# A change to a kernel

A Trainium2 kernel in raw Bass. Each change is traced through the code before it is run; then its result is given, and at the end why.

## The inputs

From the reference program:

~~~python
D_MODEL = 1024
BATCH = 1
SEQ = 128
DEPTH = 2
DEC_BATCH = 1
DEC_SEQ = 1024
PAST_LEN = 256
GRID_W = 64
HG_HEADS = 4
HG_DK = 64
HG_DV = 64
HG_QK = HG_HEADS * HG_DK
HG_W = HG_HEADS * HG_DV
DA_HEADS = 4
DA_DQK = 64
DA_DV = 2 * DA_DQK
DA_QK = 2 * DA_HEADS * DA_DQK
DA_W = DA_HEADS * DA_DV
HY_W = D_MODEL - HG_W - DA_W
HY_ORDER = 2
HY_SHORT = 3
HY_POS_EMB = 33
HY_HIDDEN = 64
HY_SHORT_DECAY_PCT = 0.3
HY_LONG_DECAY_PCT = 1.5
HY_TARGET = 1e-2
N_EXPERTS = 16
EC_CAPACITY_FACTOR = 2
D_FF_EXPERT = 1024
N_MOD = 6
CHUNK = 32
Q_BLOCK = 128
ROPE_BASE = 10000.0
NORM_EPS = 1e-6
IN_SIZES = (HG_QK, HG_QK, HG_QK, HG_W, HG_W, DA_QK, DA_QK, DA_W, (HY_ORDER + 1) * HY_W)
D_IN = 3 * HG_QK + 2 * HG_W + 2 * DA_QK + DA_W + (HY_ORDER + 1) * HY_W
kernel_name = 'hybrid_diffusion_step'
F32 = jnp.float32
~~~

The reference program's inputs, by name, type and shape:

~~~text
x_prompt: float32 [1, 128, 1024]
x_sample: float32 [1, 1024, 1024]
c: float32 [1, 1024]
cache_diff_k: float32 [1, 2, 4, 2, 256, 64]
cache_diff_v: float32 [1, 2, 4, 256, 128]
state_hgrn: float32 [1, 2, 2, 4, 64, 64]
c_ctx: float32 [1024]
norm_g: float32 [2, 2, 1024]
final_norm_g: float32 [1024]
w_mod: float32 [2, 1024, 6144]
b_mod: float32 [2, 6144]
w_in: float32 [2, 1024, 3584]
w_out: float32 [2, 1024, 1024]
hgrn_lb_logits: float32 [2, 2, 256]
hgrn_norm_g: float32 [2, 64]
diff_lambda: float32 [2, 4, 64]
diff_subln_g: float32 [2, 128]
hy_conv_w: float32 [2, 3, 768]
hy_conv_b: float32 [2, 768]
hy_filt_w1: float32 [2, 33, 64]
hy_filt_b1: float32 [2, 64]
hy_filt_w2: float32 [2, 64, 64]
hy_filt_b2: float32 [2, 64]
hy_filt_w3: float32 [2, 64, 1024]
hy_filt_freq: float32 [2, 2, 64]
hy_skip: float32 [2, 2, 256]
w_router: float32 [2, 1024, 16]
w_gate: float32 [2, 16, 1024, 1024]
w_up: float32 [2, 16, 1024, 1024]
w_down: float32 [2, 16, 1024, 1024]
~~~

## The kernel

This version passes the check below. Parts that the changes do not touch are left out, as marked.

~~~python
import math
from contextlib import ExitStack, contextmanager
import numpy as np
import concourse.bass as bass
from concourse import mybir
F32 = mybir.dt.float32
U32 = mybir.dt.uint32
I32 = mybir.dt.int32
ALU = mybir.AluOpType
ACT = mybir.ActivationFunctionType
AX = mybir.AxisListType
P = 128
D = 1024
KD = D // P
LAT, CTX = 1024, 128
TOK = LAT + CTX
NT = TOK // P
LT = LAT // P
DEPTH = 2
PAST = 256
# ... lines 21 to 23 left out
DQ = 64
DV = 128
HYW = 256
HID = 64
# ... lines 28 to 35 left out
TC = 384
LAM_INIT = [0.8 - 0.6 * math.exp(-0.3 * l) for l in range(DEPTH)]
class Count:
    def __init__(self, sem):
        self.sem, self.n = sem, 0
    def done(self, ins):
        self.n += 1
        ins.then_inc(self.sem, 1)
        return self.n
    def then_wait(self, engine, ins):
        self.done(ins)
        engine.wait_ge(self.sem, self.n)
@contextmanager
def stage(nc, m, *names):
    with ExitStack() as ctx:
        sems = {n: ctx.enter_context(nc.semaphore(n)) for n in names if n[:3] != "sw_"}
        sems.update({n: m.sw_sems[n] for n in names if n[:3] == "sw_"})
        with nc.Block() as block:
            yield block, sems
        soft = [n for n in names if n[:3] == "sw_"]
        if soft:
            nc.gpsimd.dma_reset()
            nc.all_engine_barrier()
        for s in sems.values():
            nc.sync.sem_clear(s)
        nc.all_engine_barrier()
def norm_to_channels(nc, m, l, n):
# ... lines 63 to 65 left out
    with stage(nc, m, *(f"x_loaded{t}" for t in range(NT)), "squared", "mean", "root", "inverse", "row_normed",
# ... lines 67 to 82 left out
        def _(act):
            def squares(a):
                for t in range(a * G, (a + 1) * G):
# ... lines 86 to 88 left out
                    nc.scalar.activation(sq[:, :], xbuf[:, t], ACT.Square,
                                         accum_out=m.ss[:, t:t + 1]).then_inc(s["squared"], 1)
                act.wait_ge(s["mean"], a + 1)
                nc.scalar.activation(m.rt[:, a * G:(a + 1) * G], m.ms[:, a * G:(a + 1) * G], ACT.Sqrt)                    .then_inc(s["root"], 1)
            def shape_h(a):
                for t in range(a * G, (a + 1) * G):
                    g = 0 if t < LT else 1
                    act.wait_ge(s["transposed"], 2 * t + 1)
                    for k in range(4):
                        at = (t % 4) * 1024 + k * P
                        last = nc.scalar.activation(m.hT[:, k, t * P:(t + 1) * P], m.ps[:, at:at + P], ACT.Identity,
                                                    bias=m.mod[:, shift + k, g:g + 1],
# ... lines 101 to 109 left out
        def _(dve):
            def inverse(a):
# ... lines 112 to 115 left out
                nc.vector.reciprocal(m.rs[:, r], m.rt[:, r]).then_inc(s["inverse"], 1)
# ... lines 117 to 166 left out
def project_and_recur(nc, m, l):
# ... lines 168 to 207 left out
    with stage(nc, m, *HG_NAMES, *PR_NAMES, *AT_NAMES) as (block, s):
        @block.sync
        def _(sp):
# ... lines 211 to 216 left out
            for d in range(2):
                for ct in range(2):
                    for hh in range(2):
                        r, cols = slice(hh * DQ, (hh + 1) * DQ), slice(hh * DQ, (hh + 1) * DQ)
                        sp.dma_start(m.S[d][r, ct, 0 if d == 0 else LT - 1, cols], m.d["state"][l, d, ct, r, :])\
                            .then_inc(s["state_loaded"], 16)
            def load_w(slot):
                if slot < len(W_ORDER):
                    sp.wait_ge(s["done"], end_of(W_ORDER[slot - 2]))
                    sp.dma_start(m.Wr[:, slot % 2], w_in_block(m, l, slot)).then_inc(s[f"w_loaded{slot % 2}"], 16)
            for slot, b in enumerate(W_ORDER):
                if b >= 11:
                    for jj in range(2):
                        i = (b - 11) * 2 + jj
                        sp.wait_ge(s["taken"], end_of(b, jj))
                        sp.dma_start(m.zhy_dram[i * P:(i + 1) * P, :], m.zstage[:, i % 2])\
                            .then_inc(s[f"hy_stored{i % 2}"], 16)
                if b in (9, 10):
                    for t in range(NT):
                        n = (b - 9) * NT + t
                        sp.wait_ge(s["taken"], end_of(b) - NT + t + 1)
# ... lines 238 to 271 left out
            for h in range(HEADS):
                sp.dma_start(m.o["k"][l, h].rearrange("m t d -> t m d"),
                             m.kout[:, h].rearrange("p (m d) -> p m d", d=DQ)).then_inc(s["kv_stored"], 16)
            sp.wait_ge(s["kv_stored"], 16 * (HEADS + 1))
        @block.gpsimd
        def _(pool):
# ... lines 278 to 282 left out
            nc.gpsimd.memset(m.X[:, :, :], 0.0).then_inc(s["cleared"], 1)
# ... lines 284 to 292 left out
        def _(pe):
            order = iter(range(len(PIECES)))
            def piece():
# ... lines 296 to 299 left out
                if p >= 2:
                    pe.wait_ge(s["taken"], p - 1)
# ... lines 302 to 309 left out
                last.then_inc(s["done"], 1)
            def turn_keys(i):
                pe.wait_ge(s["keys"], i + 1)
# ... lines 313 to 332 left out
            def level_scores(n):
# ... lines 334 to 351 left out
                last.then_inc(s["scores"], 1)
# ... lines 353 to 401 left out
            pe.wait_ge(s["taken"], len(PIECES))
# ... lines 403 to 407 left out
        def _(act):
            c = Count(s["act_step"])
            order = iter(range(len(PIECES)))
            def evict():
                p = next(order)
                slot, b, jj, q = PIECES[p]
                act.wait_ge(s["done"], p + 1)
                at, cols = (6 + p % 2) * 512, slice(q * TC, (q + 1) * TC)
# ... lines 416 to 422 left out
                elif b >= 11:
# ... lines 424 to 426 left out
                    out = m.zstage[:, i % 2, cols]
# ... lines 428 to 434 left out
                else:
                    if b == 5 and jj == 0 and q == 0:
                        act.wait_ge(s["s_stored"], 128)
                    out, scale = m.aqk[:, (b - 5) * 2 + jj, cols], DQ ** -0.5 if b < 7 else 1.0
                width = 256 if b in TOK_BLOCKS else TC
                nc.scalar.activation(out, m.ps[:, at:at + width], func, scale=scale).then_inc(s["taken"], 1)
                return p + 1
            def softplus(i, out, first):
                act.wait_ge(s["act_step"], first)
                n = c.done(nc.scalar.activation(T2[i], T2[i], ACT.Exp, scale=-1.0))
                act.wait_ge(s["act_step"], n)
                nc.scalar.activation(T2[i], T2[i], ACT.Ln, bias=1.0).then_inc(s[out], 1)
            act.wait_ge(s["dve_small"], 2)
            nc.scalar.activation(lb[:, 12:16], lb[:, 12:16], ACT.Exp, scale=-1.0).then_inc(s["act_small"], 1)
            act.wait_ge(s["act_small"], 1)
            nc.scalar.activation(lb[:, 12:16], lb[:, 12:16], ACT.Ln, bias=1.0).then_inc(s["act_small"], 1)
            act.wait_ge(s["lam_step"], 2)
            nc.scalar.activation(m.lam[:, 0:2], m.lam[:, 0:2], ACT.Exp).then_inc(s["lam_exp"], 1)
            for i in range(4):
                for _ in range(3):
                    here = evict()
                act.wait_ge(s["taken"], here)
                n = c.done(nc.scalar.activation(T2[i], f[i], ACT.Abs))
                softplus(i, "softplus_x", n)
            act.wait_ge(s["dve_small"], 7)
            for i in range(4):
                act.wait_ge(s["logsig"], i + 1)
                nc.scalar.activation(T2[i], T1[i], ACT.Abs, bias=lb[:, 32 + i:33 + i]).then_inc(s["diff"], 1)
                if i % 2:
                    evict()
            for i in range(4):
                nc.scalar.activation(f[i], T3[i], ACT.Exp, bias=lb[:, 28 + i:29 + i], scale=-1.0)\
                    .then_inc(s["keys_made"], 1)
            evict()
            for i in range(4):
                act.wait_ge(s["diff"], i + 1)
                c.done(nc.scalar.activation(T2[i], T2[i], ACT.Exp, scale=-1.0))
            evict()
            for i in range(4):
                act.wait_ge(s["act_step"], c.n - 3 + i)
                nc.scalar.activation(T2[i], T2[i], ACT.Ln, bias=1.0).then_inc(s["softplus_d"], 1)
# ... lines 476 to 479 left out
            def take(i):
                act.wait_ge(s["transposed"], i + 1)
                nc.scalar.activation(m.ke_t[:, :, i, :],
                                     m.ps[:, (i % 2) * 1536:(i % 2) * 1536 + TOK].rearrange("p (c n) -> p c n", n=P),
                                     ACT.Copy).then_inc(s["keys_taken"], 1)
            for i in range(4):
# ... lines 486 to 493 left out
                nc.scalar.activation(tiles(m.X[:, i % 2, 0:TOK]), A(i, 1 if i < 2 else 0), ACT.Exp)\
# ... lines 495 to 498 left out
                nc.scalar.activation(m.E[:, i % 2, 0:TOK], m.E[:, i % 2, 0:TOK], ACT.Exp)\
# ... lines 500 to 502 left out
            nc.scalar.activation(m.dec[:, :, :], m.A[:, :, :, P], ACT.Exp).then_inc(s["decay"], 1)
# ... lines 504 to 506 left out
            def weight(n):
# ... lines 508 to 510 left out
                if lev < len(LEVELS):
                    act.wait_ge(s["span"], ops[n])
                    nc.scalar.activation(m.E[:, n % 2, 0:TOK], m.E[:, n % 2, 0:TOK], ACT.Exp)\
                        .then_inc(s["weight"], 1)
                else:
                    act.wait_ge(s["scores"], n - 1)
                    for hh in range(2):
                        r = slice(hh * DQ, (hh + 1) * DQ)
                        last = nc.scalar.activation(
                            m.xq[r, n % 2, :, hh],
                            m.hq[r, ct].rearrange("p (c j two) -> p c j two", c=NT, two=2)[:, :, :, lev - len(LEVELS)],
                            ACT.Copy)
                    last.then_inc(s["plain"], 1)
            def take_out(ct):
                for g, c0 in enumerate(range(0, NT, 4)):
# ... lines 526 to 528 left out
                    nc.scalar.activation(m.o_sb[:, c0:c0 + nch, ct * P:(ct + 1) * P],
                                         m.ps[:, at:at + nch * P].rearrange("p (c n) -> p c n", n=P), ACT.Copy)\
# ... lines 531 to 543 left out
            act.wait_ge(s["step"], 3)
# ... lines 545 to 547 left out
            for j in range(2):
                act.wait_ge(s["k_turned"], j + 1)
                nc.scalar.activation(m.kctx[:, :, j * P:(j + 1) * P],
                                     m.ps[:, j * 512:(j + 1) * 512].rearrange("p (h n) -> p h n", n=P), ACT.Copy)\
# ... lines 552 to 554 left out
            for ct in range(2):
                act.wait_ge(s["hg_turned"], ct + 1)
                at = (1 - ct) * 1536
                nc.scalar.activation(m.oT[:, ct], m.ps[:, at:at + TOK], ACT.Copy)
            act.wait_ge(s["k_turned"], 3)
            nc.scalar.activation(m.kout[:, :, :], m.ps[:, 3072:3584].rearrange("p (h n) -> p h n", n=P), ACT.Copy)\
                .then_inc(s["k_taken"], 1)
        @block.vector
        def _(dve):
# ... lines 564 to 582 left out
            c.then_wait(dve, nc.vector.tensor_reduce(m.lam[:, 0:2], v[:, :, 0], AX.X, ALU.add))
            dve.wait_ge(s["lam_exp"], 1)
            c.then_wait(dve, nc.vector.tensor_tensor(m.lam[:, 2:3], m.lam[:, 1:2], m.lam[:, 0:1], ALU.subtract))
            nc.vector.tensor_tensor(m.lam[:, 3:4], m.lam[:, 2:3], m.lay[:, 2:3], ALU.subtract)
# ... lines 587 to 592 left out
            for i in range(4):
                dve.wait_ge(s["diff"], i + 1)
                g.done(nc.vector.tensor_scalar(T1[i], T1[i], lb[:, 28 + i:29 + i], lb[:, 24 + i:25 + i],
# ... lines 596 to 598 left out
            for i in range(4):
                dve.wait_ge(s["softplus_d"], i + 1)
                dve.wait_ge(s["gate_step"], i + 1)
                g.done(nc.vector.tensor_tensor(m.A[:, i, :, 1:], T1[i].rearrange("p (c t) -> p c t", t=P),
# ... lines 603 to 609 left out
            for i in range(4):
# ... lines 611 to 616 left out
                wq, wk = (m.X, m.E) if i < 2 else (m.E, m.X)
# ... lines 618 to 621 left out
                nc.vector.tensor_tensor(wk[:, i % 2, 0:TOK], f[i], wk[:, i % 2, 0:TOK], ALU.mult)\
                    .then_inc(s["keys"], 1)
# ... lines 624 to 642 left out
            def operands(n):
# ... lines 644 to 649 left out
                if n >= 2:
                    dve.wait_ge(s["scores"], n - 1)
                lo, hi = halves(m.E[:, b, 0:TOK], h)
                dve.wait_ge(s["weight"], ops[n])
                xlo, xhi = halves(m.X[:, b, 0:TOK], h)
                qlo, qhi = halves(m.hq[:, ct], h)
                klo, khi = halves(f[i], h)
                keys, wk, k0, wq, q0 = (xlo, lo, klo, hi, qhi) if d == 0 else (xhi, hi, khi, lo, qlo)
                nc.vector.tensor_tensor(keys, wk, k0, ALU.mult)
                for hh in range(2):
                    r = slice(hh * DQ, (hh + 1) * DQ)
                    last = nc.vector.tensor_tensor(queries(b, hh, h), wq[r], q0[r], ALU.mult)
                last.then_inc(s["operand"], 1)
            def place(n):
                ct, d, lev = seq[n]
                dve.wait_ge(s["scores"], n + 1)
# ... lines 666 to 683 left out
            for n, pair in enumerate(steps):
                for d, ch in pair:
                    for ct in range(2):
# ... lines 687 to 689 left out
                        for hh in range(2):
                            r = slice(hh * DQ, (hh + 1) * DQ)
                            u = m.ps[r, (n * 4 + i) * DQ:(n * 4 + i + 1) * DQ]
# ... lines 693 to 706 left out
            c = Count(s["step"])
            dve.wait_ge(s["out_taken"], 6)
            c.then_wait(dve, nc.vector.tensor_tensor(m.hsq[:, :, :], m.o_sb[:, :, :], m.o_sb[:, :, :], ALU.mult))
            c.then_wait(dve, nc.vector.tensor_reduce(sm, m.hsq.rearrange("p c (h v) -> p c h v", v=DQ), AX.X, ALU.add))
            c.then_wait(dve, nc.vector.tensor_scalar(m.small[:, 0:n_rows], m.small[:, 0:n_rows], 1.0 / DQ, EPS, ALU.mult,
                                                     ALU.add))
            dve.wait_ge(s["root"], 1)
            c.then_wait(dve, nc.vector.reciprocal(m.small[:, 0:n_rows], m.small[:, 0:n_rows]))
            c.then_wait(dve, nc.vector.tensor_tensor(o4, o4, sm.unsqueeze(3).to_broadcast([P, NT, HEADS, DQ]),
                                                     ALU.mult))
            dve.wait_ge(s["g_loaded"], 16)
            c.then_wait(dve, nc.vector.tensor_tensor(o4, o4, m.hg_gain[:, :].unsqueeze(1).unsqueeze(1)
                                                     .to_broadcast([P, NT, HEADS, DQ]), ALU.mult))
            dve.wait_ge(s["taken"], end_of(4))
            nc.vector.tensor_tensor(m.o_sb[:, :, :], m.o_sb[:, :, :], m.gate[:, :, :], ALU.mult)\
                .then_inc(s["out_ready"], 1)
            dve.wait_ge(s["tables_loaded"], 32)
            t = Count(s["turned"])
            for i in range(8):
                dve.wait_ge(s["taken"], end_of(5 + i // 2, i % 2))
                x = m.aqk[:, i, 0:LAT]
                r = m.rot[:, i % 2]
                nc.vector.stream_shuffle(r, x, [(k + 16) % 32 for k in range(32)]).then_inc(s["shuffled"], 1)
                dve.wait_ge(s["shuffled"], i + 1)
                t.then_wait(dve, nc.vector.tensor_tensor(r, r, m.sin[:, :], ALU.mult))
                dve.wait_ge(s["kept"], i + 1)
                nc.vector.tensor_tensor(x, x, r, ALU.add).then_inc(s["roped"], 1)
# ... lines 734 to 746 stand in the diff
        n = nkeys(qt) // P
        return [range(a, min(a + 4, n)) for a in range(0, n, 4)]
    first_round = [0]
# ... lines 750 to 758 stand in the diff
            for n in range(4):
                sp.dma_start(m.h_f[n].rearrange("p f c -> p (f c)"), m.spectra_dram[:, n * 2048:(n + 1) * 2048])\
                    .then_inc(s["spectra_loaded"], 16)
            sp.dma_start(m.h_mid.rearrange("p n c -> p (n c)"), m.spectra_dram[:, 8192:9728])\
                .then_inc(s["spectra_loaded"], 16)
# ... lines 764 to 788 stand in the diff
                qt, h = jobs[n]
                g = first_round[n] + r
                if g:
                    pe.wait_ge(s["taken"], g)
                if r < 2:
                    pe.wait_ge(s["combined"], 2 * n + (r if qt < LT else 1) + 1)
                for k, j in enumerate(rounds(qt)[r]):
                    last = nc.tensor.transpose(m.ps[:, 3072 + k * P:3072 + (k + 1) * P],
                                               m.prob[:, n % 2, 0, j * P:(j + 1) * P], m.ident[:, :])
                last.then_inc(s["turned"], 1)
            def values(n, r):
                if n < 0 or n >= NJ or r >= len(rounds(jobs[n][0])):
                    return
                qt, h = jobs[n]
                pe.wait_ge(s["taken"], first_round[n] + r + 1)
                if n and r == 0:
                    pe.wait_ge(s["row_out"], n)
                nk = nkeys(qt) // P
                for j in rounds(qt)[r]:
                    if qt == LT:
                        v = m.av[:, LT, h * DV:(h + 1) * DV]
                    elif j < LT:
                        v = m.av[:, j, h * DV:(h + 1) * DV]
                    else:
                        v = m.vctx[:, j - LT, h, :]
                    last = nc.tensor.matmul(m.ps[:, 3584:3584 + DV], m.aT[:, n % 2, j, :], v, start=(j == 0),
# ... lines 815 to 825 stand in the diff
                values(n - 1, 1)
                values(n - 1, 2)
                turn(n, 0)
        @block.vector
        def _(dve):
            c = Count(s["ratio"])
            st = Count(s["step"])
# ... lines 833 to 859 stand in the diff
                                                   ALU.mult, ALU.add).then_inc(s["combined"], 1)
            maxima(0)
            for n in range(NJ):
                maxima(n + 1)
# ... lines 864 to 883 stand in the diff
                js = rounds(jobs[n][0])[r]
                act.wait_ge(s["turned"], first_round[n] + r + 1)
                if n >= 2 and r == 0:
                    act.wait_ge(s["valued"], n - 1)
                nc.scalar.activation(m.aT[:, n % 2, js[0]:js[-1] + 1, :].rearrange("p a b -> p (a b)"),
                                     m.ps[:, 3072:3072 + len(js) * P], ACT.Copy).then_inc(s["taken"], 1)
            def out(n):
                if n < 0:
                    return
                qt, h = jobs[n]
# ... lines 894 to 906 stand in the diff
PI_BELOW = 3.1415925
def spectrum_outputs():
    lat = [("lat", n, ft) for n in (0, 1, 3, 2) for ft in range(4)]
    return [("ctx", 0, 0), ("ctx", 1, 0), ("alt", 1, 0)] + lat[:4] + [("alt", 0, 0)] + lat[4:]
SPECTRA = spectrum_outputs()
MOD_AFTER = {4: 5, 6: 6, 9: 7, 11: 8, 14: 9, 16: 10, 18: 11}
FOLD_ORDER = [LT] + list(range(LT))
def modulate_and_filter(nc, m, l):
    NBUF, PC = 5, 512
    HB = NMOD * D // PC
    G = KD // 4
    with stage(nc, m, *(f"w_loaded{b}" for b in range(NBUF)), "w_used", "mod_small", "cond_ready", "rows_kept", "turned", "step",
               "small_loaded", "decay_loaded", "biased", "hidden", "argued", "reduced", "sine", "taps_done", "taps",
               "magnitude", "mag_used", "folded", "unfolded", "table", "norm", "unit0", "unit1", "unit2", "unit3",
               "spectrum", "taken", "edge", "f_stored") as (block, s):
        @block.sync
        def _(sp):
# ... lines 924 to 936 left out
            for i, u in enumerate((0, 1, 2, 3)):
# ... lines 938 to 944 left out
            for i, u in enumerate((6, 7)):
# ... lines 946 to 949 left out
            for i, u in enumerate((4, 5)):
# ... lines 951 to 962 left out
        def _(pe):
# ... lines 964 to 1014 left out
            for o, (kind, n, ft) in enumerate(SPECTRA):
                if o >= 4:
                    pe.wait_ge(s["taken"], o - 3)
                bank = slice((o % 4) * 512, (o % 4 + 1) * 512)
# ... lines 1019 to 1030 left out
                else:
                    part, par = divmod(n, 2)
                    slot = 0 if n in (0, 3) else 2
                    if ft == 0:
                        for i in range(2):
                            pe.wait_ge(s[f"unit{slot + i}"], 16 if n < 2 else 32)
                        if part == 0:
# ... lines 1038 to 1040 left out
                    for jt in range(4):
                        src = m.fold[:, 4 * par + jt, :] if part == 0 else m.hf[:, 4 * par + jt, 512:1024]
# ... lines 1043 to 1049 left out
        def _(act):
            def keep(b):
# ... lines 1052 to 1054 left out
                nc.scalar.activation(m.mod_rows[:, b % 2, :], m.ps[:, 3072:3584], ACT.Copy)\
                    .then_inc(s["rows_kept"], 1)
            act.wait_ge(s["biased"], 1)
            for layer in range(2):
                act.wait_ge(s["hidden"], layer + 1)
                nc.scalar.activation(m.hy_a[0:HID, :], m.ps[0:HID, 0:TOK], ACT.Identity,
                                     bias=m.hy_bf[0:HID, layer:layer + 1], scale=m.hy_bf[0:HID, 2 + layer:3 + layer])\
# ... lines 1062 to 1075 left out
        def _(dve):
            c = Count(s["step"])
# ... lines 1078 to 1100 left out
            c.done(nc.vector.memset(m.hf[0:1, LT, 512:1024], 0.0))
            c.done(nc.vector.memset(m.hf[0:1, 0, 512:1024], 0.0))
            dve.wait_ge(s["step"], c.n)
# ... lines 1104 to 1114 left out
            for src, rn, length in ((2560, m.hy_rn[:, 1, :], CTX), (2048, m.hy_rn[:, 0, :], LAT / 2)):
                c.then_wait(dve, nc.vector.reciprocal(rn, m.ps[:, src:src + 512]))
                c.done(nc.vector.tensor_scalar(rn, rn, 1.0 / length, None, ALU.mult))
            for t in range(2, LT):
                fold(t)
            dve.wait_ge(s["step"], c.n)
            def take(o):
                kind, n, ft = SPECTRA[o]
                dve.wait_ge(s["spectrum"], o + 1)
                bank = slice((o % 4) * 512, (o % 4 + 1) * 512)
                if kind == "alt":
                    out = m.f_mid[0:1, 0, :] if n == 0 else m.f_nyq[0:1, :]
                    nc.vector.scalar_tensor_tensor(out, m.ps[0:1, bank], 0.5, m.hy_rn[0:1, n, :], ALU.mult, ALU.mult)\
                        .then_inc(s["taken"], 1)
                else:
                    out = m.f_lat[:, n, ft, :] if kind == "lat" else m.f_ctx[:, n, :]
                    nc.vector.tensor_tensor(out, m.ps[:, bank], m.hy_rn[:, 0 if kind == "lat" else 1, :], ALU.mult)\
                        .then_inc(s["taken"], 1)
            take(0)
            take(1)
            dve.wait_ge(s["taken"], 2)
            nc.vector.memset(m.f_ctx[0:1, 1, :], 0.0)
            c.then_wait(dve, nc.vector.tensor_copy(m.f_nyq[:, :], m.f_ctx[:, 0, :]))
            c.done(nc.vector.tensor_scalar(m.f_ctx[0:1, 0, :], m.f_ctx[0:1, 0, :], 0.5, None, ALU.mult))
# ... lines 1139 to 1145 left out
            dve.wait_ge(s["taken"], 4)
            c.then_wait(dve, nc.vector.tensor_copy(m.f_mid[:, 0, :], m.f_lat[:, 0, 0, :]))
            c.done(nc.vector.tensor_scalar(m.f_lat[0:1, 0, 0, :], m.f_lat[0:1, 0, 0, :], 0.5, None, ALU.mult))
            for o in range(7, 12):
                take(o)
            dve.wait_ge(s["taken"], 9)
            for n in (1, 2):
                c.done(nc.vector.tensor_copy(m.f_mid[:, n, :], m.f_lat[:, 1, 0, :]))
            dve.wait_ge(s["step"], c.n)
            c.done(nc.vector.tensor_scalar(m.f_lat[0:1, 1, 0, :], m.f_lat[0:1, 1, 0, :], 0.5, None, ALU.mult))
            for o in range(12, 16):
                take(o)
            dve.wait_ge(s["taken"], 13)
            for n, sign in ((1, 0.5), (2, -0.5)):
                c.done(nc.vector.tensor_scalar(m.f_mid[0:1, n, :], m.f_lat[0:1, 3, 0, :], sign, None, ALU.mult))
            dve.wait_ge(s["step"], c.n)
            dve.wait_ge(s["taken"], 16)
# ... lines 1163 to 1165 left out
            dve.wait_ge(s["taken"], 20)
# ... lines 1167 to 1181 left out
def hyena_and_finish(nc, m, l):
# ... lines 1183 to 1196 left out
    with stage(nc, m, *(f"unit{u}" for u in range(8)), *(f"inv{u}" for u in range(8)), *(f"z{j}" for j in range(6)),
# ... lines 1198 to 1336 left out
        def _(act):
# ... lines 1338 to 1373 left out
            nc.scalar.activation(m.hu[:, LT, :], m.ps[:, 7 * 512 + 256:8 * 512], ACT.Copy).then_inc(s["hu_ctx"], 1)
            take(1)
        @block.vector
        def _(dve):
# ... lines 1378 to 1394 left out
            def finish_attention():
                c = Count(s["row_step"])
                dve.wait_ge(s["square"], 1)
                c.then_wait(dve, nc.vector.tensor_reduce(sm, sq4, AX.X, ALU.add))
# ... lines 1399 to 1402 left out
                c.then_wait(dve, nc.vector.reciprocal(m.small[:, 0:n_rows], m.small[:, 0:n_rows]))
# ... lines 1404 to 1406 left out
            def products(order, ct):
                n = 2 * order + ct
                cols = slice(order * HYW + ct * P, order * HYW + (ct + 1) * P)
# ... lines 1410 to 1449 left out
            def ctx_products(order):
                cols = slice(order * HYW, (order + 1) * HYW)
# ... lines 1452 to 1456 left out
                q.then_wait(dve, nc.vector.tensor_tensor(tmp, ui, m.c_f[:, 1, cols], ALU.mult))
                q.done(nc.vector.tensor_tensor(m.c_yr[:, :], m.c_yr[:, :], tmp, ALU.subtract))
                q.then_wait(dve, nc.vector.tensor_tensor(m.c_yi[:, :], ur, m.c_f[:, 1, cols], ALU.mult))
                q.then_wait(dve, nc.vector.tensor_tensor(tmp, ui, m.c_nyq[:, cols], ALU.mult))
# ... lines 1461 to 1492 left out
def gate_rows(nc, m, block_engines, s, which):
    dve, pe = block_engines
    col = (3 * which + 2) * KD
# ... lines 1496 to 1511 left out
def project_out_and_norm(nc, m, l):
    shift, scale = 3 * KD, 4 * KD
    with stage(nc, m, "w_loaded0", "w_loaded1", "x_loaded0", "x_loaded1", "x_loaded2", "diag", "diag_used", "rows_ready",
# ... lines 1515 to 1588 left out
        def _(dve):
# ... lines 1590 to 1600 left out
            for t in range(NT):
# ... lines 1602 to 1615 left out
                nc.vector.reciprocal(m.rs[:, t:t + 1], m.rt[:, t:t + 1]).then_inc(s["inverse"], 1)
# ... lines 1617 to 1626 left out
        def _(act):
            def shape_h(t):
                g = 0 if t < LT else 1
                act.wait_ge(s["transposed"], 2 * t + 1)
                for k in range(4):
                    at = 2048 + k * P
                    last = nc.scalar.activation(m.hT[:, k, t * P:(t + 1) * P], m.ps[:, at:at + P], ACT.Identity,
                                                bias=m.mod[:, shift + k, g:g + 1], scale=m.mod[:, scale + k, g:g + 1])
# ... lines 1635 to 1662 left out
def route_and_experts(nc, m, l):
# ... lines 1664 to 1667 left out
    with stage(nc, m, "centred", "exps", "aff", "turned", "aff_t", "found", "cast", "rev_loaded", "sel_turned", "sel_kept",
# ... lines 1669 to 1706 left out
        def _(pe):
# ... lines 1708 to 1735 left out
            def turn_rows(e, g):
# ... lines 1737 to 1744 left out
                for k in range(g * HK, (g + 1) * HK):
                    last = nc.tensor.transpose(m.ps[:, 3072 + k * P:3072 + (k + 1) * P],
                                               m.rows_l[:, e % 2, k * P:(k + 1) * P], m.ident[:, :])
# ... lines 1748 to 1750 left out
            for e in range(E):
# ... lines 1752 to 1801 left out
                for k in range(KD):
                    last = nc.tensor.transpose(m.ps[:, 2048 + k * P:2048 + (k + 1) * P], m.yT[:, k, 0:CAP_L],
                                               m.ident[:, :])
                last.then_inc(s["y_turned"], 1)
            pe.wait_ge(s["out_l"], E)
            for g in range(2):
                for k in range(KD):
                    last = nc.tensor.transpose(m.ps[:, g * D + k * P:g * D + (k + 1) * P],
                                               m.yp[:, k, g * P:(g + 1) * P], m.ident[:, :])
# ... lines 1811 to 1818 left out
        def _(act):
            act.wait_ge(s["centred"], 1)
            nc.scalar.activation(m.aff[:, :, :], m.aff[:, :, :], ACT.Exp).then_inc(s["exps"], 1)
            act.wait_ge(s["turned"], 1)
            nc.scalar.activation(m.aff_t[0:E2, 0:LAT // 2], m.ps[0:E2, 512:1024], ACT.Copy).then_inc(s["aff_t"], 1)
            nc.scalar.activation(m.aff_t[0:E, LAT // 2:LAT // 2 + P], m.ps[0:E, 1024:1024 + P], ACT.Copy)\
                .then_inc(s["aff_t"], 1)
            act.wait_ge(s["sel_turned"], 1)
            nc.scalar.activation(m.sel.rearrange("p n e -> p (n e)"), m.ps[:, 2048:2048 + 2 * E2], ACT.Copy)\
                .then_inc(s["sel_kept"], 1)
            for e in range(E):
# ... lines 1830 to 1839 left out
                for n in range(8):
                    act.wait_ge(s["down_done"], e * 8 + n + 1)
                    at = (4 + n % 2) * 512
                    for a, b, g in ((0, CAP_L, 0), (CAP_L, CAP, 1)):
                        last = nc.scalar.activation(m.yT[:, n, a:b], m.ps[:, at + a:at + b], ACT.Copy,
# ... lines 1845 to 1847 left out
            nc.scalar.activation(m.p_y[:, 1], m.ps[:, D:2 * D], ACT.Copy).then_inc(s["p_rows"], 1)
        @block.vector
        def _(dve):
# ... lines 1851 to 1854 left out
            c.then_wait(dve, nc.vector.tensor_reduce(sm, lg, AX.X, ALU.max))
# ... lines 1856 to 1858 left out
            c.then_wait(dve, nc.vector.tensor_reduce(sm, m.aff[:, :, :], AX.X, ALU.add))
            c.then_wait(dve, nc.vector.reciprocal(sm, sm))
            half = LT // 2
            for cols, out in ((slice(0, half), m.affp[:, 0:half, 0:E]), (slice(half, LT), m.affp[:, 0:half, 32:E2]),
                              (slice(LT, NT), m.affp[:, half:half + 1, 0:E])):
                n = cols.stop - cols.start
                nc.vector.tensor_tensor(out, m.aff[:, cols, :], sm[:, cols].unsqueeze(2).to_broadcast([P, n, E]),
                                        ALU.mult).then_inc(s["aff"], 1)
            dve.wait_ge(s["aff_t"], 2)
            for rows, a, b, r0, rounds in ((E2, 0, LAT // 2, 0, RL), (E, LAT // 2, LAT // 2 + P, CAP_L, RP)):
                v = m.aff_t[0:rows, a:b]
                for r in range(rounds):
                    best = m.topv[0:rows, r0 + 8 * r:r0 + 8 * (r + 1)]
                    c.then_wait(dve, nc.vector.max(best, v))
                    c.done(nc.vector.max_index(m.topi[0:rows, r0 + 8 * r:r0 + 8 * (r + 1)], best, v))
# ... lines 1874 to 1880 left out
            for n, src in enumerate((m.topv, m.topf)):
                nc.vector.tensor_tensor(m.spread[0:E, n].rearrange("p (e c) -> p e c", c=CAP_P),
                                        src[0:E, CAP_L:CAP].unsqueeze(1).to_broadcast([E, E, CAP_P]),
                                        m.ident[0:E, 0:E].unsqueeze(2).to_broadcast([E, E, CAP_P]), ALU.mult)\
# ... lines 1885 to 1893 left out
            c.done(nc.vector.tensor_tensor(m.gate_l[:, 0:E], m.sel[:, 0, 0:E], late_v, ALU.max))
            c.done(nc.vector.tensor_tensor(m.late[:, :], m.sel[:, 0, 0:E], late_v, ALU.is_lt))
            dve.wait_ge(s["found"], c.n)
            c.then_wait(dve, nc.vector.copy_predicated(m.sel[:, 1, 0:E], m.late[:, :], late_i))
# ... lines 1898 to 1940 left out
def epilogue(nc, m):
    with stage(nc, m, *(f"x_loaded{t}" for t in range(NT)), "g_loaded", "squared", "mean", "root", "inverse", "gained",
# ... lines 1943 to 1955 left out
        def _(act):
            for a in range(NT // G):
                for t in range(a * G, (a + 1) * G):
                    act.wait_ge(s[f"x_loaded{t}"], 16)
                    nc.scalar.activation(m.er_d[:, t], m.er_x[:, t], ACT.Square, accum_out=m.ss[:, t:t + 1])\
# ... lines 1961 to 1965 left out
        def _(dve):
            for a in range(NT // G):
                r = slice(a * G, (a + 1) * G)
# ... lines 1969 to 1972 left out
                nc.vector.reciprocal(m.rs[:, r], m.rt[:, r]).then_inc(s["inverse"], 1)
# ... lines 1974 to 1983 left out
def build(nc, d, outs):
# ... lines 1985 to 1987 left out
    with ExitStack() as ctx:
        def sb(name, shape, dt=F32):
            return ctx.enter_context(nc.sbuf_tensor(name, shape, dt))
        m.ps = ctx.enter_context(nc.psum_tensor("ps", [P, 8 * 512], F32))
        m.ident = sb("ident", [P, P])
# ... lines 1993 to 2002 left out
        m.lam = sb("lam", [P, 4])
        m.lay = sb("lay", [P, 4])
        m.hg_gain = sb("hg_gain", [P, DQ])
        arena = sb("arena", [P, ARENA])
        def view(at, *dims):
            n = int(np.prod(dims))
            assert at + n <= ARENA, (at, dims)
            a = arena[:, at:at + n]
            names = "abcd"[:len(dims)]
            if len(dims) == 1:
                return a
            return a.rearrange(f"p ({' '.join(names)}) -> p {' '.join(names)}", **dict(zip(names, dims)))
        m.view = view
# ... lines 2016 to 2024 left out
        m.S = [view(31780, 2, NT, P), view(34084, 2, NT, P)]
        m.X = view(36388, 2, TOK)
# ... lines 2027 to 2030 left out
        m.mask = view(47908, 2, 9, 64).bitcast(U32)
        m.zstage = view(49060, 2, TOK)
        m.tstage = view(51364, 4, 256)
        m.lamv = view(51364, 4 * DQ)
        m.hsq, m.gate = view(22528, NT, 256), view(24832, NT, 256)
        m.aqk = view(31780, 2 * HEADS, TOK)
        m.av = view(43300, NT, HEADS * DV)
        m.cos, m.sin = view(13312, LAT), view(14336, LAT)
        m.rot = view(15360, 2, LAT)
        m.kout = view(17408, HEADS, P)
        m.kraw = view(18176, 2, HEADS, P)
        m.kctx = view(40996, HEADS, PAST)
# ... lines 2043 to 2051 stand in the diff
        m.hv = view(17408, 6, TOK)
        m.ctab = view(24320, 3, CTX)
        m.c_yi = view(24704, HYW)
        m.h_f = [view(25088 + 2048 * n, LT // 2, 512) for n in range(3)] + [view(47908, LT // 2, 512)]
        m.h_mid = view(50864, 3, 512)
        m.hys = view(31232, 2, 4, LT // 2, P)
        m.htmp = view(35328, 2, LT // 2, P)
        m.hu = view(36352, NT, HYW)
        m.funit = view(38656, 8, 2, LAT // 2)
        m.c_f = view(46848, 2, 512)
        m.c_nyq = view(49956, 512)
        m.c_yr = view(50468, HYW)
        m.alt = sb("alt_sb", [P, 1])
# ... lines 2065 to 2085 left out
        m.late = view(12768, E).bitcast(U32)
# ... lines 2087 to 2115 left out
        m.ctx_table = view(51712, 2, CTX)
# ... lines 2117 to 2134 left out
def prologue(nc, m):
    with stage(nc, m, "loaded", "copied", "silu") as (block, s):
        @block.sync
        def _(sp):
# ... lines 2139 to 2141 left out
            sp.dma_start(m.ident[:, :], m.d["ident"]).then_inc(s["loaded"], 16)
# ... lines 2143 to 2154 left out
def host_arrays(i):
# ... lines 2156 to 2164 left out
    a["ident"] = np.eye(P, dtype=f)
# ... lines 2166 to 2168 left out
    a["state"] = i["state_hgrn"][0].reshape(2, 2, 2, P, DQ)
# ... lines 2170 to 2172 left out
    col = np.arange(64)
    for n, h in enumerate(LEVELS):
        blk = (col // h)[None]
        mask[:, 0, n] = (key // (2 * h) == blk) & (key % (2 * h) < h)
        mask[:, 1, n] = (key // (2 * h) == blk) & (key % (2 * h) >= h)
    for par in range(2):
        mask[:, :, len(LEVELS) + par] = (key == 2 * col + par)[:, None]
    a["hg_mask"] = mask
    pos = np.arange(LAT)
    sub = np.arange(P) % DQ
# ... lines 2183 to 2189 left out
    a["diff_lambda"] = i["diff_lambda"].reshape(DEPTH, 4 * DQ)
# ... lines 2191 to 2202 left out
    for name, length in (("lat", LAT), ("ctx", CTX)):
        order = np.concatenate([np.arange(0, LAT, 2), np.arange(1, LAT, 2)]) if length == LAT else np.arange(CTX)
# ... lines 2205 to 2212 left out
    n = np.arange(CTX)
    ang = np.pi * (np.outer(n, n) % (2 * CTX)) / CTX
# ... lines 2215 to 2240 left out
OUTS = {"x": (TOK, D), "k": (DEPTH, HEADS, 2, CTX, DQ), "v": (DEPTH, HEADS, CTX, DV),
        "s": (DEPTH, 2, HEADS, DQ, DQ)}
def kernel(**inputs):
# ... lines 2244 to 2247 left out
    ins = {n: nc.dram_tensor("in_" + n, a.shape, mybir.dt.from_np(a.dtype), kind="ExternalInput").ap()
           for n, a in arrays.items()}
    outs = {n: nc.dram_tensor("out_" + n, shape, F32, kind="ExternalOutput").ap() for n, shape in OUTS.items()}
# ... lines 2251 to 2254 left out
~~~

## The check

Each version is built for the chip and then run in the instruction-level simulator with its race detector on. The run must end, and the outputs must be finite and agree with the reference within bounds. A version can fail by a data race, a semaphore race, a deadlock, NaN or inf, wrong values, a read of memory that it has not written, or a refusal by the build. The simulator fills memory that was never written with NaN and refuses most reads of bytes that still belong to an earlier tile.

## Change 1, to the kernel above

~~~diff
--- before.py
+++ after.py
@@ -734,13 +734,11 @@
 def attention(nc, m, l):
     jobs = [(qt, h) for qt in range(NT) for h in range(HEADS)]
     NJ = len(jobs)
-    SPLIT = 768
-    def early_keys(qt, h):
+    GROUPS = ((0, 512), (512, LAT), (LAT, LAT + PAST))
+    def group_keys(qt, h, g):
         if qt == LT:
-            return [(0, m.aqk[:, 4 + h, LAT:TOK])]
-        return [(0, m.aqk[:, 4 + h, 0:512]), (512, m.aqk[:, 4 + h, 512:SPLIT])]
-    def late_keys(qt, h):
-        return [] if qt == LT else [(0, m.aqk[:, 4 + h, SPLIT:LAT]), (256, m.kctx[:, h, :])]
+            return m.aqk[:, 4 + h, LAT:TOK]
+        return m.kctx[:, h, :] if g == 2 else m.aqk[:, 4 + h, GROUPS[g][0]:GROUPS[g][1]]
     def nkeys(qt):
         return CTX if qt == LT else LAT + PAST
     def rounds(qt):
@@ -750,9 +748,9 @@
     for qt, _ in jobs:
         first_round.append(first_round[-1] + len(rounds(qt)))
     n_late = LT * HEADS
-    banks_early = m.ps[:, 0:2048].rearrange("p (mp x) -> p mp x", mp=2)
-    banks_late = m.ps[:, 2048:3072].rearrange("p (mp x) -> p mp x", mp=2)
-    with stage(nc, m, "spectra_loaded", "early_scores", "late_scores", "step", "peak", "early_probs", "late_probs", "ratio", "combined",
+    banks = [m.ps[:, 1024 * g:1024 * (g + 1)].rearrange("p (mp x) -> p mp x", mp=2)[:, :, 0:b - a]
+             for g, (a, b) in enumerate(GROUPS)]
+    with stage(nc, m, "spectra_loaded", "scores0", "scores1", "scores2", "step", "peak", "probs0", "probs1", "probs2", "ratio", "combined",
                "turned", "taken", "valued", "row_out") as (block, s):
         @block.sync
         def _(sp):
@@ -764,25 +762,18 @@
             sp.wait_ge(s["spectra_loaded"], 80)
         @block.tensor
         def _(pe):
-            def score(cols, banks, qt, h, done):
-                for col, keys in cols:
-                    for mp in range(2):
-                        r = slice(mp * DQ, (mp + 1) * DQ)
-                        last = nc.tensor.matmul(banks[:, mp, col:col + keys.shape[1]], m.aqk[r, h, qt * P:(qt + 1) * P],
-                                                keys[r], start=True, stop=True)
-                last.then_inc(s[done], 1)
-            def early(n):
-                if n >= NJ:
+            def score(n, g):
+                if n >= (n_late if g else NJ):
                     return
+                qt, h = jobs[n]
                 if n:
-                    pe.wait_ge(s["early_probs"], 2 * n)
-                score(early_keys(*jobs[n]), banks_early, *jobs[n], "early_scores")
-            def late(n):
-                if n >= n_late:
-                    return
-                if n:
-                    pe.wait_ge(s["late_probs"], 2 * n)
-                score(late_keys(*jobs[n]), banks_late, *jobs[n], "late_scores")
+                    pe.wait_ge(s[f"probs{g}"], 2 * n)
+                keys = group_keys(qt, h, g)
+                for mp in range(2):
+                    r = slice(mp * DQ, (mp + 1) * DQ)
+                    last = nc.tensor.matmul(banks[g][:, mp, 0:keys.shape[1]], m.aqk[r, h, qt * P:(qt + 1) * P],
+                                            keys[r], start=True, stop=True)
+                last.then_inc(s[f"scores{g}"], 1)
             def turn(n, r):
                 if n < 0 or n >= NJ or r >= len(rounds(jobs[n][0])):
                     return
@@ -815,11 +806,11 @@
                                             stop=(j == nk - 1))
                 if j == nk - 1:
                     last.then_inc(s["valued"], 1)
-            early(0)
-            late(0)
+            for g in range(3):
+                score(0, g)
             for n in range(NJ + 1):
-                early(n + 1)
-                late(n + 1)
+                for g in range(3):
+                    score(n + 1, g)
                 turn(n - 1, 1)
                 values(n - 1, 0)
                 turn(n - 1, 2)
@@ -833,27 +824,30 @@
             def maxima(n):
                 if n >= NJ:
                     return
-                dve.wait_ge(s["early_scores"], n + 1)
+                dve.wait_ge(s["scores0"], n + 1)
                 if n >= n_late:
-                    nc.vector.tensor_reduce(m.nmax[:, n, :], banks_early[:, :, 0:CTX], AX.X, ALU.max, negate=True)\
+                    nc.vector.tensor_reduce(m.nmax[:, n, :], banks[0][:, :, 0:CTX], AX.X, ALU.max, negate=True)\
                         .then_inc(s["peak"], 1)
                     return
-                st.done(nc.vector.tensor_reduce(m.part[:, n % 2, 0, :], banks_early[:, :, 0:SPLIT], AX.X, ALU.max, negate=True))
-                dve.wait_ge(s["late_scores"], n + 1)
-                st.then_wait(dve, nc.vector.tensor_reduce(m.part[:, n % 2, 1, :], banks_late[:, :, :], AX.X, ALU.max,
-                                                          negate=True))
-                nc.vector.tensor_tensor(m.nmax[:, n, :], m.part[:, n % 2, 0, :], m.part[:, n % 2, 1, :], ALU.min)\
+                for g in range(3):
+                    if g:
+                        dve.wait_ge(s[f"scores{g}"], n + 1)
+                    st.done(nc.vector.tensor_reduce(m.part[:, n % 2, :, g], banks[g], AX.X, ALU.max))
+                dve.wait_ge(s["step"], st.n)
+                nc.vector.tensor_reduce(m.nmax[:, n, :], m.part[:, n % 2], AX.X, ALU.max, negate=True)\
                     .then_inc(s["peak"], 1)
             def combine(n):
                 qt = jobs[n][0]
                 p = m.prob[:, n % 2, :, 0:nkeys(qt)]
-                dve.wait_ge(s["early_probs"], 2 * (n + 1))
+                dve.wait_ge(s["probs0"], 2 * (n + 1))
+                total = m.sums[:, n, :, 0]
                 if n < n_late:
-                    dve.wait_ge(s["late_probs"], 2 * (n + 1))
-                    c.then_wait(dve, nc.vector.tensor_tensor(m.sums[:, n, 0, :], m.sums[:, n, 0, :], m.sums[:, n, 1, :],
-                                                             ALU.add))
-                c.then_wait(dve, nc.vector.reciprocal(m.rsum[:, n, :], m.sums[:, n, 0, :]))
-                c.then_wait(dve, nc.vector.scalar_tensor_tensor(m.mix[:, n:n + 1], m.sums[:, n, 0, 0:1], m.lam[:, 3:4],
+                    dve.wait_ge(s["probs1"], 2 * (n + 1))
+                    dve.wait_ge(s["probs2"], 2 * (n + 1))
+                    total = m.total[:, n, :]
+                    c.then_wait(dve, nc.vector.tensor_reduce(total, m.sums[:, n], AX.X, ALU.add))
+                c.then_wait(dve, nc.vector.reciprocal(m.rsum[:, n, :], total))
+                c.then_wait(dve, nc.vector.scalar_tensor_tensor(m.mix[:, n:n + 1], total[:, 0:1], m.lam[:, 3:4],
                                                                 m.rsum[:, n, 1:2], ALU.mult, ALU.mult))
                 for a, b in ((0, 512), (512, LAT + PAST)) if qt < LT else ((0, CTX // 2), (CTX // 2, CTX)):
                     nc.vector.scalar_tensor_tensor(p[:, 0, a:b], p[:, 1, a:b], m.mix[:, n:n + 1], p[:, 0, a:b],
@@ -864,20 +858,18 @@
                 combine(n)
         @block.scalar
         def _(act):
-            def probs(n, late):
-                if n >= (n_late if late else NJ):
+            def probs(n, g):
+                if n >= (n_late if g else NJ):
                     return
-                if not late:
+                if g == 0:
                     act.wait_ge(s["peak"], n + 1)
                     if n >= 2:
                         act.wait_ge(s["turned"], first_round[n - 1])
-                a, b = (SPLIT, LAT + PAST) if late else (0, SPLIT if n < n_late else CTX)
-                banks = banks_late if late else banks_early
+                a, b = GROUPS[g] if n < n_late else (0, CTX)
                 for mp in range(2):
-                    nc.scalar.activation(m.prob[:, n % 2, mp, a:b], banks[:, mp, 0:b - a], ACT.Exp,
-                                         bias=m.nmax[:, n, mp:mp + 1],
-                                         accum_out=m.sums[:, n, int(late), mp:mp + 1])\
-                        .then_inc(s["late_probs" if late else "early_probs"], 1)
+                    nc.scalar.activation(m.prob[:, n % 2, mp, a:b], banks[g][:, mp, 0:b - a], ACT.Exp,
+                                         bias=m.nmax[:, n, mp:mp + 1], accum_out=m.sums[:, n, mp, g:g + 1])\
+                        .then_inc(s[f"probs{g}"], 1)
             def take(n, r):
                 if n < 0 or n >= NJ or r >= len(rounds(jobs[n][0])):
                     return
@@ -894,13 +886,14 @@
                 act.wait_ge(s["valued"], n + 1)
                 nc.scalar.activation(m.o_att[:, qt, h * DV:(h + 1) * DV], m.ps[:, 3584:3584 + DV], ACT.Identity,
                                      scale=m.rsum[:, n, 0:1]).then_inc(s["row_out"], 1)
-            probs(0, False)
+            probs(0, 0)
             for n in range(NJ + 2):
-                probs(n, True)
+                probs(n, 1)
+                probs(n, 2)
                 out(n - 2)
                 for r in range(3):
                     take(n - 1, r)
-                probs(n + 1, False)
+                probs(n + 1, 0)
 MAGIC = 12582912.0
 TWO_PI_HI = 6.28125
 TWO_PI_LO = 2 * math.pi - 6.28125
@@ -2043,9 +2036,9 @@
         m.vctx = view(42020, 2, HEADS, DV)
         m.prob = view(17408, 2, 2, LAT + PAST)
         m.aT = view(22528, 2, (LAT + PAST) // P, P)
-        m.nmax, m.rsum, m.sums = view(50176, 40, 2), view(50256, 40, 2), view(50336, 40, 2, 2)
-        m.mix = view(50496, 40)
-        m.part = view(50536, 2, 2, 2)
+        m.nmax, m.rsum, m.sums = view(50176, 40, 2), view(50256, 40, 2), view(50336, 40, 2, 3)
+        m.mix, m.total = view(50576, 40), view(50616, 40, 2)
+        m.part = view(50696, 2, 2, 3)
         m.o_att = view(9216, NT, 512)
         m.z = [view(at, TOK) for at in (13824, 14976, 16128, 6912, 8064, 6912)]
         m.iunit = view(9216, 8, 2, LAT // 2)
~~~

### Trace

1. The diff, hunk by hunk.
   - Keys: `early_keys`/`late_keys` become `GROUPS = ((0, 512), (512, LAT), (LAT, LAT + PAST))` and `group_keys`. They read `m.aqk` and `m.kctx`.
   - PSUM: `banks_early`/`banks_late` become the list `banks`. Semaphores `scores0..2` and `probs0..2` replace four names.
   - PE: `score(n, g)` replaces `early`/`late`, and the call order is per group.
   - DVE `maxima`: three reduces into `m.part[:, n % 2, :, g]`, one wait, then one negated reduce into `m.nmax`.
   - DVE `combine`: waits on three probs semaphores, with `total` held in `m.total` or `m.sums[:, n, :, 0]`.
   - ACT: `probs(n, g)`, accumulating into `m.sums[:, n, mp, g:g + 1]`.
   - Arena: `sums` grows, `mix` and `part` move, `total` is new.

2. PSUM geometry. `1024 * g` with `mp=2` gives halves of 512 columns. Group 0 uses banks 0 and 1, group 1 banks 2 and 3, group 2 banks 4 and 5 with 256 columns each. Transposes stay at 3072 (bank 6) and values at 3584 (bank 7). Widths are 512, 512 and 256, so each matmul fits one bank. The two `mp` matmuls use partitions 0-63 and 64-127, which are different row tiles. The Trainium skill's PSUM page warns against two row tiles writing one bank; here `mp` 0 and 1 land in different banks. Closed.

3. Shapes. `group_keys` for `qt < LT` returns [128,512], [128,512] or `m.kctx[:, h, :]` [128,256]; for `qt == LT` it returns [128,128]. `banks[g][:, mp, 0:keys.shape[1]]` matches each. `keys[r]` and `m.aqk[r, h, ...]` share start partition 0 or 64. Every matmul has `start=True, stop=True` and is alone in its bank, so no flag clears a neighbour's bits.

4. Is every score column read also written? For n < 32, the reduce over `banks[g]` reads 2x512, 2x512 and 2x256 columns, all written by `score(n, g)`. For n = 32..35 the reduce takes `banks[0][:, :, 0:CTX]`, 128 columns, all written. ACT reads `0:b - a` with the same widths. The probability columns land at 0:512, 512:1024 and 1024:1280, which matches `j < LT` for `av` and `j - LT` for `vctx`.

5. Bank reuse. `score(n, g)` waits `probs{g} >= 2 * n`. For n = 1 that is 2, both halves of job 0; for n = 31 it is 62; for n = 32, g = 0 it is 64. Groups 1 and 2 stop at n = 31, because `n >= (n_late if g else NJ)` returns. Each job adds two to the probs semaphore of each group that it has, so no other increment meets the count. Could DVE still be reading? `probs(n, 0)` waits `peak >= n + 1`, and the peak instruction stands after `dve.wait_ge(s["step"], st.n)`, which covers all three bank reduces. `probs(n, 1)` and `probs(n, 2)` come later in the ACT program, after that wait. Closed.

6. Does ACT see scores of groups 1 and 2 without a wait of its own? DVE waits `scores1` and `scores2` at n + 1 before its reduces, and peak follows them. The chain PE, DVE, ACT orders it. Only the last of two matmuls increments; the Trainium skill's TensorE page says matmuls complete in program order, different row tiles included.

7. Bank conflicts between DVE and ACT. `maxima(n + 1)` may run while ACT works on job n. It touches group g only after `scores{g} >= n + 2`, which the PE reaches only after `probs{g} >= 2 * (n + 1)`, so ACT has left those banks. In the middle, at n = 15, DVE may read banks 0 and 1 while ACT reads banks 2 and 3; those are disjoint. Closed.

8. `part`. The three reduces write element sets {0,3}, {1,4}, {2,5} of a six-element slot, with input [P,2,w] and output [P,2]. They are disjoint. The only reader follows the wait at `st.n` = 3, 6, ..., 96, which is the full count each time, so the same-engine read after write is covered. Reuse of a slot by `maxima(n + 2)` comes after `combine(n)`, whose `probs0` wait implies peak n + 1, hence the old read is finished. The result is minus the maximum over three group maxima, the same quantity as the former minimum of negated maxima.

9. `sums` and `total`. For n < 32, `combine` waits all three probs semaphores at `2 * (n + 1)`, then reduces [P,2,3] over X into `m.total[:, n, :]` [P,2] with a wait. `reciprocal` and the `mix` instruction read it afterwards, each through `then_wait`. For n >= 32 only `g = 0` was accumulated; `total = m.sums[:, n, :, 0]` reads elements 0 and 3 and leaves the unwritten columns alone. `total[:, 0:1]` is a [P,1] tensor operand and `m.rsum[:, n, 1:2]` the multiplying one. The formula remains sum0 * lam / sum1.

10. Progress. PE: `score(0, 0..2)`, then `score(1, *)` waits probs at 2. ACT runs `probs(0,0)` after peak 1, then `probs(0,1)` and `probs(0,2)`; none depends on `score(1, *)`. `probs(1,0)` then needs peak 2, which follows `score(1, *)`. DVE passes `maxima(1)` and runs `combine(0)`, which releases `turn(0,0)`. At PE trip n = 1, `score(2, *)` needs probs at 4, given by ACT trip 1 before any `take(0, r)`. `take(0,0)` then lets `turn(0,1)` go.
    Middle trip n = 15: `score(16, *)` needs 32, met by `probs(15, *)`, which stand before `take(14, r)`; `probs(16,0)` needs turned at `first_round[15]`, supplied by `turn(14, 1)` and `turn(14, 2)`.
    Change of kind: `score(32,0)` waits 64 and groups 1 and 2 return on all three engines. Last: `probs(39,0)` uses peak 40, and `out(39)` runs at ACT trip 41. No cycle.

11. Reuse of `prob`. The wait `turned >= first_round[n - 1]` now sits in `g == 0`, ahead of groups 1 and 2 in ACT's program. Turned of job n - 2 follows both combined increments of that job, so both halves of the slot are free.

12. Arena. `sums` is 240 elements: 50336 to 50576. `mix` runs to 50616, `total` (80) to 50696, `part` (12) to 50708. The spectra loads in this stage write `h_f[3]`, 47908 to 49956, and `h_mid` from 50864. Does the growth reach it? 50708 < 50864, so no. `av` ends at 47908. `c_nyq` and `c_yr` overlap, but they are hyena buffers filled in a later stage, after the stage barrier; `zstage` (49060 to 51364) belongs to the earlier stage and already covered the old addresses. Some arena views are left out, so an unseen live buffer between 50544 and 50708 cannot be excluded by print.

13. Weighing. No deciding line shows a fault. The riskiest access is the ACT read of groups 1 and 2 without its own score wait; it closes by DVE's waits on `scores1` and `scores2` before the peak increment. Second is the new `total`/`part` space, which ends 156 elements short of `h_mid`. The forecast is a pass.

Verdict before the run: it passes the check (chance of passing: 94 in 100).

### Result

The version passed the check. It also gave the right result on a Trainium2 chip.

## Why change 1 passed

A near version failed with a data race:

~~~text
PsumBankConflict: PSUM bank conflict (core 0): PE WRITE(ps) and the earlier PE WRITE(ps) both use PSUM bank 4, partitions 0-31, and nothing orders them: the earlier instruction is PE instruction #1624 and engine PE is only synchronized with PE instructions through #1619. PSUM collision: two Tensor Engine matmuls from different row tiles (stationary operands at SBUF partitions 0 and 64, tiling mode 64x128) write the same PSUM bank quadrant (partitions 0-127 and 0-127) without ordering. The PE array runs different row tiles of one tiling mode concurrently; on trn2 this is NRT error 1004 (PSUM_COLLISION) at 4 or more fp32 columns per matmul and silently wrong sums at 1-2 columns.
[cut]
~~~

From that version to this one:

~~~diff
--- before.py
+++ after.py
@@ -749,5 +749,6 @@
         first_round.append(first_round[-1] + len(rounds(qt)))
     n_late = LT * HEADS
-    banks = [m.ps[:, a:b].rearrange("p (mp x) -> p mp x", mp=2) for a, b in ((0, 1024), (1024, 2048), (2048, 2560))]
+    banks = [m.ps[:, 1024 * g:1024 * (g + 1)].rearrange("p (mp x) -> p mp x", mp=2)[:, :, 0:b - a]
+             for g, (a, b) in enumerate(GROUPS)]
     with stage(nc, m, "spectra_loaded", "scores0", "scores1", "scores2", "step", "peak", "probs0", "probs1", "probs2", "ratio", "combined",
                "turned", "taken", "valued", "row_out") as (block, s):
@@ -779,12 +780,11 @@
                 qt, h = jobs[n]
                 g = first_round[n] + r
-                if g >= 2:
-                    pe.wait_ge(s["taken"], g - 1)
+                if g:
+                    pe.wait_ge(s["taken"], g)
                 if r < 2:
                     pe.wait_ge(s["combined"], 2 * n + (r if qt < LT else 1) + 1)
                 for k, j in enumerate(rounds(qt)[r]):
-                    at = (5 + g % 2) * 512 + k * P
-                    last = nc.tensor.transpose(m.ps[:, at:at + P], m.prob[:, n % 2, 0, j * P:(j + 1) * P],
-                                               m.ident[:, :])
+                    last = nc.tensor.transpose(m.ps[:, 3072 + k * P:3072 + (k + 1) * P],
+                                               m.prob[:, n % 2, 0, j * P:(j + 1) * P], m.ident[:, :])
                 last.then_inc(s["turned"], 1)
             def values(n, r):
@@ -878,7 +878,6 @@
                 if n >= 2 and r == 0:
                     act.wait_ge(s["valued"], n - 1)
-                at = (5 + (first_round[n] + r) % 2) * 512
                 nc.scalar.activation(m.aT[:, n % 2, js[0]:js[-1] + 1, :].rearrange("p a b -> p (a b)"),
-                                     m.ps[:, at:at + len(js) * P], ACT.Copy).then_inc(s["taken"], 1)
+                                     m.ps[:, 3072:3072 + len(js) * P], ACT.Copy).then_inc(s["taken"], 1)
             def out(n):
                 if n < 0:
~~~

The risk is in `score(n, g)`. It runs `mp` 0 from SBUF partition 0 and `mp` 1 from partition 64 with no wait between them. These are different row tiles, so their outputs must not share a PSUM bank. The rule is in the message and on the Trainium skill's PSUM page.

`m.ps[:, 1024 * g:1024 * (g + 1)]`, split by `mp=2` and trimmed by `[:, :, 0:b - a]`, gives each half its own 512-column bank. Group 2 starts at columns 2048 and 2560, banks 4 and 5, with 256 used in each.

The near version took `(2048, 2560)` and halved it. Its two 256-column outputs, at 2048 and 2304, both lay in bank 4. The message names bank 4 and stationary operands at partitions 0 and 64, which fits these two matmuls. Groups 0 and 1 already had 512 columns per half.

The near version's transposes alternated between banks 5 and 6 through `(5 + g % 2) * 512`. With bank 5 now holding scores, they stay at 3072, bank 6. `pe.wait_ge(s["taken"], g)` then makes each round wait until ACT has copied the previous one out.

The trace in hindsight. The forecast was right. Step 2 decided it: it placed the halves of group 2 in banks 4 and 5 and applied the row-tile rule, exactly what the near version breaks.

Step 10 has a false detail: "needs probs at 4, given by ACT trip 1". For group 0 the fourth increment comes from `probs(n + 1, 0)` at the end of ACT trip 0; only groups 1 and 2 get theirs in trip 1. Progress is unaffected.

Step 12's space sums recount correctly: `part` ends at 50708, 156 elements short of `h_mid`. Its doubt about left-out arena views rested on unprinted lines; the correct outputs show no harmful overlap in this run. Step 13's ranking put the missing ACT score wait first, while the closest failure was the bank layout of step 2.

To carry over. When score groups are repacked in PSUM, compute the bank of each half written from partitions 0 and 64. A group narrower than 512 columns per half still needs two banks if nothing orders the two matmuls, and other users of the added bank must move if nothing orders them against the scores.
